# A change to a kernel

A Trainium2 kernel in Tile for eight cores. Each change is traced through the code before it is run; then its result is given, and at the end why.

## The inputs

From the reference program:

~~~python
D_MODEL = 1024
BATCH = 1
SEQ = 512
DEPTH = 2
HEAD_DIM = 64
FOX_HEADS = 8
NSA_HEADS = 8
NSA_KV_HEADS = 2
NSA_GROUP = NSA_HEADS // NSA_KV_HEADS
CMP_BLOCK = 32
CMP_STRIDE = 16
CMP_HIDDEN = 4 * HEAD_DIM
SEL_BLOCK = 64
SEL_TOPK = 16
WINDOW = 512
Q_BLOCK = 128
ROPE_THETA = 500000.0
ROPE_DIM = HEAD_DIM // 4
D_FF = 4 * D_MODEL
RMS_EPS = 1e-6
FORGET_BIAS_INIT = 3.0
FORCE_SCORE = 1e6
NEG_BIG = -1e30
FOX_W = FOX_HEADS * HEAD_DIM
NSA_W = NSA_HEADS * HEAD_DIM
KV_W = NSA_KV_HEADS * HEAD_DIM
SPLITS = (FOX_W, FOX_W, FOX_W, FOX_HEADS, NSA_W, 6 * KV_W, 3 * NSA_HEADS, D_MODEL, D_MODEL)
D_IN = sum(SPLITS)
kernel_name = 'hybrid_fox_nsa_block'
_drawn_inputs = setup_float32
def setup_float32(seed: int = 0) -> dict:
    key = jax.random.key(0)
    ks = jax.random.split(key, 17)
    f32 = jnp.float32
    nrm = lambda k, shape, fan_in: jax.random.normal(k, shape, f32) * fan_in ** -0.5
    return {
        'x': jax.random.normal(ks[0], (BATCH, SEQ, D_MODEL), f32),
        'norm_mix': 1.0 + 0.02 * jax.random.normal(ks[1], (DEPTH, D_MODEL), f32),
        'w_in': nrm(ks[2], (DEPTH, D_MODEL, D_IN), D_MODEL),
        'b_forget': FORGET_BIAS_INIT + 0.1 * jax.random.normal(ks[3], (DEPTH, FOX_HEADS), f32),
        'cmp_pos': 0.02 * jax.random.normal(ks[4], (DEPTH, 2, CMP_BLOCK, HEAD_DIM), f32),
        'cmp_w1': nrm(ks[5], (DEPTH, 2, CMP_BLOCK * HEAD_DIM, CMP_HIDDEN), CMP_BLOCK * HEAD_DIM),
        'cmp_b1': 0.02 * jax.random.normal(ks[6], (DEPTH, 2, CMP_HIDDEN), f32),
        'cmp_w2': nrm(ks[7], (DEPTH, 2, CMP_HIDDEN, HEAD_DIM), CMP_HIDDEN),
        'cmp_b2': 0.02 * jax.random.normal(ks[8], (DEPTH, 2, HEAD_DIM), f32),
        'w_o_fox': nrm(ks[9], (DEPTH, FOX_W, D_MODEL), FOX_W),
        'w_o_nsa': nrm(ks[10], (DEPTH, NSA_W, D_MODEL), NSA_W),
        'w_out': nrm(ks[11], (DEPTH, D_MODEL, D_MODEL), D_MODEL),
        'norm_mlp': 1.0 + 0.02 * jax.random.normal(ks[12], (DEPTH, D_MODEL), f32),
        'w_up': nrm(ks[13], (DEPTH, D_MODEL, D_FF), D_MODEL),
        'w_down': 0.5 * nrm(ks[14], (DEPTH, D_FF, D_MODEL), D_FF),
        'norm_final': 1.0 + 0.02 * jax.random.normal(ks[15], (D_MODEL,), f32),
    }
def setup_float32(seed=0):
    import zlib
    import numpy as np
    out = dict(_drawn_inputs(seed))
    spreads = {}
    factors = {'norm_mix': 6.233,
     'b_forget': 3.511,
     'cmp_pos': 8.0,
     'cmp_b1': 8.0,
     'cmp_b2': 7.141,
     'norm_mlp': 3.565,
     'norm_final': 2.855}
    for name, (base, spread) in spreads.items():
        noise = np.random.default_rng([zlib.crc32(name.encode()), seed]).standard_normal(out[name].shape)
        drawn = base * np.exp(spread * noise) if base else spread * noise
        out[name] = __import__('jax').numpy.asarray(drawn.astype(out[name].dtype))
    for name, factor in factors.items():
        out[name] = (out[name] * factor).astype(out[name].dtype)
    return out
def setup_inputs():
    return {k: jnp.asarray(v).astype(jnp.bfloat16) for k, v in setup_float32(0).items()}
~~~

## The kernel

This version passes the check below. Parts that the changes do not touch are left out, as marked.

~~~python
import numpy as np
from concourse import mybir, bass
BF = mybir.dt.bfloat16
F32 = mybir.dt.float32
F16 = mybir.dt.float16
FR = mybir.dt.float32r
AF = mybir.ActivationFunctionType
ALU = mybir.AluOpType
AX = mybir.AxisListType
T, D, DFF, L = 512, 1024, 4096, 2
NEG = -1e30
AXES = ("core_a", "core_b", "hbm")
def input_shard_spec():
    return {
        "b_forget": (None, AXES),
        "w_o_fox": (None, None, AXES),
        "w_o_nsa": (None, None, AXES),
        "w_out": (None, None, AXES),
        "w_up": (None, None, AXES),
        "w_down": (None, AXES, None),
    }
def _tables():
    p = np.arange(128)
    ident = np.eye(128, dtype=np.float32)
    mqk = np.where(p[None, :] > p[:, None], NEG, 0.0).astype(np.float32)
    mkq = mqk.T.copy()
    q = np.arange(512)
    n = np.arange(32)
    inval = (16 * n[None, :] + 31 > q[:, None]) | (n[None, :] > 30)
    mcq = np.where(inval, NEG, 0.0).astype(np.float32)
    mcq_t = mcq.reshape(4, 128, 32).transpose(1, 0, 2).reshape(128, 128)
    mcn = np.zeros((128, 512), np.float32)
    mcn[:32] = mcq.T
    tri = np.ones((128, 512), np.float32)
    tri[:, :128] = p[:, None] <= p[None, :]
    sel = np.zeros((128, 4), np.float32)
    sel[96:100] = np.eye(4)
    bfc = np.concatenate([ident, mqk, mkq, mcq_t, mcn, tri, sel], axis=1)
    inv = (500000.0 ** (-np.arange(8, dtype=np.float32) / 8)).astype(np.float32)
    ang = q[:, None].astype(np.float32) * inv[None, :]
    cos, sin = np.cos(ang), np.sin(ang)
    rt = np.concatenate([cos, cos, -sin, sin], axis=1)
    rt = rt.reshape(4, 128, 32).transpose(1, 0, 2).reshape(128, 128)
    angc = (np.arange(128) * 16 + 31).astype(np.float32)[:, None] * inv[None, :]
    rc = np.concatenate([np.cos(angc), np.cos(angc), -np.sin(angc), np.sin(angc)], axis=1)
    msk = np.zeros((128, 1), np.float32)
    msk[65] = 1.0
    fc = np.concatenate([ident, rt, rc, msk], axis=1).astype(np.float32)
    return bfc.astype(np.float32), fc
def kernel(tc, ins, outs):
    nc = tc.nc
# ... lines 52 to 57 left out
        bfc_d = nc.inline_tensor(bfc_np.astype(ml_dtypes.bfloat16), name="cbf")
    except ImportError:
        bfc_d = nc.inline_tensor(bfc_np, name="cbf")
    fc_d = nc.inline_tensor(fc_np, name="cf32")
    NB, NF = bfc_np.shape[1], fc_np.shape[1]
    def dep(a, b):
        tc.add_manual_dep(
            a.ins, b.ins.name,
            mybir.DependencyInfo(mybir.DependencyClass.Sync, mybir.DependencyReason.DATA),
            reason="pace loads",
        )
    with tc.sbuf_pool(name="sb", bufs=1) as sb, tc.sbuf_pool(name="wk", bufs=2) as wk, \
            tc.psum_pool(name="ps", bufs=8) as pp:
        def S(shape, dt=BF, name=None):
            return sb.tile(shape, dt, name=name)
        def ps(shape=(128, 512), dt=F32):
            return pp.tile(list(shape), dt, name="b", tag="b", bufs=5)
        def pso(shape):
            return pp.tile(list(shape), F32, name="o", tag="o", bufs=3)
        cb = S([128, NB], BF, "cb")
        cf = S([128, NF], F32, "cf")
        p_all = [S([128, 8, 256], BF, f"p_all{h}") for h in range(2)]
        x5_all = [[S([128, 8, 260], F16, f"x5_all{l}{h}") for h in range(2)] for l in range(2)]
        x_tok = [p_all[t // 2][:].rearrange("p a b -> p (a b)")[:, 1024 * (t % 2):1024 * (t % 2) + 1024] for t in range(4)]
        xv = ins["x"][0].rearrange("(t p) d -> p t d", p=128)
        for t in range(4):
            nc.sync.dma_start(out=x_tok[t], in_=xv[:, t])
        nc.sync.dma_start(out=cb[:], in_=bfc_d[:, :])
        nc.scalar.dma_start(out=cf[:], in_=fc_d[:, :])
        ident = cb[:, 0:128]
        mqk = cb[:, 128:256]
        mkq = cb[:, 256:384]
        mcq = cb[:, 384:512].rearrange("p (t n) -> p t n", t=4)
        tri4 = cb[:, 1024:1536]
        sel = cb[:, 1536:1540]
        identf = cf[:, 0:128]
        rt = cf[:, 128:256].rearrange("p (t r) -> p t r", t=4)
        rc = cf[:, 256:288]
        msk = cf[:, 288:289]
        ones = S([128, 128], BF, "ones")
        nc.vector.memset(ones[:], 1.0)
        onesf = S([128, 128], F32, "onesf")
        nc.vector.memset(onesf[:], 1.0)
        mhalf = S([128, 4], F32, "mhalf")
        nc.vector.memset(mhalf[:], -0.5)
        gfull = S([128, 8], F32, "gfull")
        gsl = S([128, 4], F32, "gsl")
        grow = S([8, 128], BF, "grow")
        nc.scalar.dma_start(out=grow[:], in_=ins["norm_mix"][0].rearrange("(k p) -> k p", p=128))
        W = []
        loads = [[], []]
        KV = 2056
        def load_layer(l):
            w = {}
            win = ins["w_in"][l].rearrange("(k p) c -> p k c", p=128)
            w["ta"] = S([128, 8, 388], BF, f"wta{l}")
            w["fk"] = S([128, 8, 256], BF, f"wfk{l}")
            w["g"] = S([128, 8, 256], BF, f"wg{l}")
# ... lines 116 to 123 left out
            w["b2"] = S([32, 2, 64], BF, f"b2_{l}")
            w["bf"] = S([128, 1], BF, f"bf{l}")
            grp = pid // 4
            sub = pid % 4
            def ld(o, i):
                loads[l].append(nc.sync.dma_start(out=o, in_=i))
            def kv(i):
                return win[:, :, bass.ds(grp * 64 + (KV + 128 * i), 64)]
            def hd(base):
                return win[:, :, bass.ds(pid * 64 + base, 64)]
            ld(w["fk"][:, :, 128:192], kv(0))
            ld(w["fk"][:, :, 192:256], kv(1))
            ld(w["fk"][:, :, 0:64], hd(0))
            ld(w["fk"][:, :, 64:128], hd(512))
            for i, src in enumerate((hd(1544), kv(2), kv(4), kv(3), hd(1024), kv(5))):
                ld(w["ta"][:, :, 64 * i:64 * i + 64], src)
            ld(w["ta"][:, :, 384:385], win[:, :, bass.ds(pid + 1536, 1)])
            ld(w["ta"][:, :, 385:388], win[:, :, bass.ds(pid * 3 + 2824, 3)])
            ld(w["bf"][:], ins["b_forget"][l:l + 1, :].broadcast_to([128, 1]))
            for j in range(2):
                w1v = ins["cmp_w1"][l, j].rearrange("(s d) h -> d s h", d=64)
                js = slice(64 * j, 64 * j + 64)
                ld(w["w1"][js], w1v[:, :, bass.ds(sub * 64, 64)])
                ld(w["pos"][:, js], ins["cmp_pos"][l, j])
                ld(w["b1"][js], ins["cmp_b1"][l, j, bass.ds(sub * 64, 64)].rearrange("(p o) -> p o", o=1))
                ld(w["w2"][js], ins["cmp_w2"][l, j, bass.ds(sub * 64, 64), :])
                ld(w["b2"][:, j], ins["cmp_b2"][l, j:j + 1, :].broadcast_to([32, 64]))
            for i in range(2):
                ld(w["g"][:, :, 128 * i:128 * i + 128], win[:, :, bass.ds(pid * 128 + (2848 + 1024 * i), 128)])
# ... lines 153 to 166 left out
        for i, (nm, l) in enumerate((("norm_mlp", 0), ("norm_mix", 1), ("norm_mlp", 1), ("norm_final", None))):
# ... lines 168 to 174 left out
        Kf = [S([128, 256], FR, f"Kf{h}") for h in range(2)]
# ... lines 176 to 179 left out
        V = [S([128, 3, 65], F16, f"V{t}") for t in range(4)]
        Vc = S([32, 65], F16, "Vc")
        sgx = S([128, 4, 4], F32, "sgx")
# ... lines 183 to 198 left out
        identr = S([128, 128], FR, "identr")
# ... lines 200 to 220 left out
        def own_slices():
            pgs = ps((128, 4))
            nc.tensor.matmul(pgs[:], lhsT=grs[:], rhs=ident[0:4, 0:4], start=True, stop=True)
            nc.vector.tensor_copy(out=gsl[:], in_=pgs[:])
            xs = [None, None]
            for h in range(2):
                pt = ps((128, 256), BF)
                for t in range(2):
                    nc.tensor.transpose(pt[:, 128 * t:128 * t + 128], xsl[:, 2 * h + t], ident)
                xs[h] = wk.tile([128, 256], F32, name=f"xs{h}", bufs=2)
                nc.vector.tensor_copy(out=xs[h][:], in_=pt[:])
            return xs
        def rstd_of(ssq, n, nm):
            r = wk.tile([128, n], F32, name=nm)
            re = wk.tile([128, n], F32, name=nm + "e")
            nc.vector.tensor_scalar(out=re[:], in0=ssq, scalar1=1.0 / 1024, scalar2=1e-6, op0=ALU.mult, op1=ALU.add)
            nc.gpsimd.tensor_tensor(out=r[:], in0=re[:], in1=mhalf[:, 0:n], op=ALU.pow)
            return r
        def row_bcast(r, h, nm, bufs=1):
            rb = wk.tile([128, 256], F32, name=nm, bufs=bufs)
            pb = ps((128, 256))
            for t in range(2):
                dg = wk.tile([128, 128], F32, name="dg")
                nc.vector.tensor_scalar(out=dg[:], in0=identf, scalar1=r[:, t:t + 1], scalar2=None, op0=ALU.mult)
                nc.tensor.matmul(pb[:, 128 * t:128 * t + 128], lhsT=onesf[:], rhs=dg[:], start=True, stop=True)
            nc.scalar.copy(out=rb[:], in_=pb[:])
            return rb
        def recv_rstd(xa, nm):
            sm = wk.tile([128, 2], F32, name=nm + "s")
            v = xa[:, :, 256:260].bitcast(F32)
            nc.vector.tensor_reduce(out=sm[:], in_=v.rearrange("p r t -> p t r"), axis=AX.X, op=ALU.add)
            return rstd_of(sm[:], 2, nm)
        def payload(x_new, gcol, nm):
            pay = wk.tile([128, 260], F16, name=nm)
            sq = wk.tile([128, 256], BF, name="payq")
            nc.scalar.activation(out=sq[:], in_=x_new[:], func=AF.Square)
            nc.vector.tensor_scalar(out=pay[:, 0:256], in0=x_new[:], scalar1=gcol, scalar2=None, op0=ALU.mult)
            pq = ps((128, 2))
            for t in range(2):
                nc.tensor.matmul(pq[:, t:t + 1], lhsT=sq[:, 128 * t:128 * t + 128], rhs=ones[:, 0:1], start=True, stop=True)
            nc.vector.tensor_copy(out=pay[:, 256:260].bitcast(F32), in_=pq[:])
            return pay
        GR = [list(range(8))]
        AGP = "R p f -> S p R f"
        A2AP = "R p S f -> S p R f"
        def layer(l, cc, sems, xk, rstd, xs):
            w = W[l]
            def ag(dst, src, i):
                U = mybir.dt.uint32
                inc = cc.remote_dma_broadcast_einops(dst[:].bitcast(U), src.bitcast(U), remote_sem=sems[i], repeat=AGP)
                cc.wait_inc(sems[i], inc, acquire=[dst[:]])
            marks = {}
            wd = w
            b1f = wk.tile([128, 1], F32, name="b1f")
            def pos_bias():
                ppos = ps((128, 32), BF)
                nc.tensor.transpose(ppos[:], w["pos"][:], ident[0:32, 0:32])
                posT = wk.tile([128, 32], BF, name="posT", bufs=1)
                nc.vector.tensor_copy(out=posT[:], in_=ppos[:])
                hp = [ps((128, 1)), ps((128, 1))]
                for s in range(32):
                    for j in range(2):
                        js = slice(64 * j, 64 * j + 64)
                        nc.tensor.matmul(hp[j][js], lhsT=w["w1"][js, s], rhs=posT[js, s:s + 1], start=(s == 0), stop=(s == 31))
                for j in range(2):
                    js = slice(64 * j, 64 * j + 64)
                    nc.vector.tensor_tensor(out=b1f[js], in0=hp[j][js], in1=w["b1"][js], op=ALU.add)
            fg = wk.tile([128, 4, 4], F32, name="fg")
            kcv = wk.tile([128, 512], F16, name="kcv", bufs=1)
            rb = [None, None]
            qkn = [wk.tile([128, 2, 3, 64], FR, name=f"qkn{h}", bufs=1) for h in range(2)]
            pfk = [None, None]
            def fk_mm(h):
                pfk[h] = ps((128, 2, 256))
                for i in (1, 0):
                    for k in range(8):
                        nc.tensor.matmul(pfk[h][:, i], lhsT=w["fk"][:, k, 128 * i:128 * i + 128], rhs=xk(h, k), start=(k == 0), stop=(k == 7))
            def fk_evac(h):
                hc = slice(256 * h, 256 * h + 256)
                nc.vector.tensor_tensor(out=kcv[:, hc], in0=pfk[h][:, 1], in1=rb[h][:], op=ALU.mult)
                nc.vector.scalar_tensor_tensor(out=Qf[h][0:64], in0=pfk[h][0:64, 0], scalar=0.125, in1=rb[h][0:64], op0=ALU.mult, op1=ALU.mult)
                nc.vector.tensor_tensor(out=Kf[h][0:64], in0=pfk[h][64:128, 0], in1=rb[h][64:128], op=ALU.mult)
            def ta_mm(h):
                pa = []
                for t in range(2):
                    p = ps((128, 388))
                    for k in range(8):
                        nc.tensor.matmul(p[:], lhsT=xk(h, k)[:, 128 * t:128 * t + 128], rhs=w["ta"][:, k], start=(k == 0), stop=(k == 7))
                    pa.append(p)
                return pa
            def ta_evac(h, pa):
                for t in range(2):
                    tt = 2 * h + t
                    r = rstd[h][:, t:t + 1]
                    nc.vector.tensor_scalar(out=qkn[h][:, t].rearrange("p a b -> p (a b)"), in0=pa[t][:, 0:192], scalar1=r, scalar2=None, op0=ALU.mult)
                    nc.scalar.activation(out=V[tt][:, :, 0:64], in_=pa[t][:, 192:384].rearrange("p (a b) -> p a b", a=3), func=AF.Copy, scale=r)
                    nc.scalar.activation(out=fg[:, tt], in_=pa[t][:, 384:388], func=AF.Copy, scale=r)
                c4 = rt[:, 2 * h:2 * h + 2, :].unsqueeze(2)
                q = qkn[h]
                ra = wk.tile([128, 2, 3, 16], F32, name="ra")
                rbb = wk.tile([128, 2, 3, 16], F32, name="rbb")
                nc.vector.tensor_tensor(out=ra[:], in0=q[:, :, :, 0:16], in1=c4[:, :, :, 0:16].broadcast_to([128, 2, 3, 16]), op=ALU.mult)
                nc.vector.tensor_tensor(out=rbb[:, :, :, 0:8], in0=q[:, :, :, 8:16], in1=c4[:, :, :, 16:24].broadcast_to([128, 2, 3, 8]), op=ALU.mult)
                nc.vector.tensor_tensor(out=rbb[:, :, :, 8:16], in0=q[:, :, :, 0:8], in1=c4[:, :, :, 24:32].broadcast_to([128, 2, 3, 8]), op=ALU.mult)
                nc.vector.tensor_tensor(out=q[:, :, :, 0:16], in0=ra[:], in1=rbb[:], op=ALU.add)
            def nsa_tr(h):
                pT = ps((128, 2, 256))
                for t in range(2):
                    ts = slice(128 * t, 128 * t + 128)
                    nc.tensor.matmul(pT[:, 0, ts], lhsT=qkn[h][:, t, 0:2].rearrange("p a b -> p (a b)"), rhs=identr[:], start=True, stop=True)
                    nc.tensor.matmul(pT[0:64, 1, ts], lhsT=qkn[h][:, t, 2], rhs=identr[:], start=True, stop=True)
                nc.scalar.mul(out=Qn[h][0:64], in_=pT[0:64, 0], mul=0.125)
                nc.vector.tensor_copy(out=Ks[h][0:64], in_=pT[64:128, 0])
                nc.scalar.copy(out=Kw[h][0:64], in_=pT[0:64, 1])
            lfn = wk.tile([128, 4, 2, 2], BF, name="lfn")
            def forget():
                bfz = wk.tile([128, 1], F32, name="bfz")
                z = wk.tile([128, 4], F32, name="z")
                za = wk.tile([128, 4], F32, name="za")
                zl = wk.tile([128, 4], F32, name="zl")
                zr = wk.tile([128, 4], F32, name="zr")
                nc.gpsimd.tensor_copy(out=bfz[:], in_=w["bf"][:])
                nc.vector.tensor_scalar(out=z[:], in0=fg[:, :, 0], scalar1=bfz[:], scalar2=None, op0=ALU.add)
                nc.vector.scalar_tensor_tensor(out=za[:], in0=z[:], scalar=-1.0, in1=z[:], op0=ALU.mult, op1=ALU.max)
                tg_ = wk.tile([128, 4, 3], F32, name="tgs")
                nc.scalar.activation(out=tg_[:], in_=fg[:, :, 1:4], func=AF.Tanh, scale=0.5)
                nc.scalar.activation(out=zl[:], in_=za[:], func=AF.Exp, scale=-1.0)
                nc.scalar.activation(out=zl[:], in_=zl[:], func=AF.Ln, bias=1.0)
                nc.vector.tensor_scalar(out=zr[:], in0=z[:], scalar1=-1.0, scalar2=0.0, op0=ALU.mult, op1=ALU.max)
                for i, gi in ((0, 1), (2, 2), (3, 0)):
                    nc.vector.tensor_scalar(out=sgx[:, :, i], in0=tg_[:, :, gi], scalar1=0.5, scalar2=0.5, op0=ALU.mult, op1=ALU.add)
                nc.vector.tensor_tensor(out=zl[:], in0=zl[:], in1=zr[:], op=ALU.add)
                zlb = zl[:].unsqueeze(2).broadcast_to([128, 4, 2])
                nc.vector.tensor_copy(out=lfn[:, :, 0, :], in_=zlb)
                nc.vector.tensor_tensor(out=lfn[:, :, 1, :], in0=zlb, in1=lfn[:, :, 0, :], op=ALU.subtract)
            def cumsum():
                pc = ps((128, 512))
                for j in range(4):
                    for e in range(2):
                        nc.tensor.matmul(pc[64:66, 128 * j:512], lhsT=lfn[:, j, e, :], rhs=tri4[:, 0:512 - 128 * j],
                                         start=(j == 0 and e == 0), stop=(j == 3 and e == 1))
                chi = wk.tile([128, 512], FR, name="chi", bufs=1)
                nc.vector.tensor_scalar(out=chi[64:66, :], in0=pc[64:66, :], scalar1=msk[64:66, :], scalar2=None, op0=ALU.mult)
                for h in range(2):
                    hc = slice(256 * h, 256 * h + 256)
                    nc.vector.tensor_tensor(out=Kf[h][64:66, :], in0=pc[64:66, hc], in1=chi[64:66, hc], op=ALU.subtract)
            def cmp_mlp():
                hh = [ps((128, 31)), ps((128, 31))]
                for s in range(32):
                    for j in range(2):
                        js = slice(64 * j, 64 * j + 64)
                        nc.tensor.matmul(hh[j][js], lhsT=w["w1"][js, s], rhs=kcv[js, bass.ds(s, 31, step=16)], start=(s == 0), stop=(s == 31))
                u = wk.tile([128, 31], F32, name="u")
                u2 = wk.tile([128, 31], F32, name="u2")
                hg = wk.tile([128, 31], F16, name="hg")
                for j in range(2):
                    js = slice(64 * j, 64 * j + 64)
                    nc.vector.tensor_scalar(out=u[js], in0=hh[j][js], scalar1=b1f[js], scalar2=None, op0=ALU.add)
                nc.vector.tensor_tensor(out=u2[:], in0=u[:], in1=u[:], op=ALU.mult)
                nc.vector.tensor_scalar(out=u2[:], in0=u2[:], scalar1=0.044715, scalar2=1.0, op0=ALU.mult, op1=ALU.add)
                nc.vector.tensor_tensor(out=u2[:], in0=u2[:], in1=u[:], op=ALU.mult)
                nc.scalar.activation(out=u2[:], in_=u2[:], func=AF.Tanh, scale=0.7978845608028654)
                nc.vector.scalar_tensor_tensor(out=hg[:], in0=u2[:], scalar=1.0, in1=u[:], op0=ALU.add, op1=ALU.mult)
                return hg
            def cmp_send(hg):
                pk = [ps((32, 64)), ps((32, 64))]
                cpay = wk.tile([32, 128], F32, name="cpay", bufs=1)
                for j in range(2):
                    js = slice(64 * j, 64 * j + 64)
                    nc.tensor.matmul(pk[j][0:31], lhsT=hg[js], rhs=w["w2"][js], start=True, stop=True)
                nc.vector.tensor_scalar(out=cpay[0:31, 0:64], in0=pk[0][0:31], scalar1=0.5, scalar2=None, op0=ALU.mult)
                nc.scalar.mul(out=cpay[0:31, 64:128], in_=pk[1][0:31], mul=0.5)
                inc = cc.remote_dma_broadcast_einops(c_all[0:31], cpay[0:31], remote_sem=sems[10], repeat=AGP)
                cc.wait_inc(sems[10], inc, acquire=[c_all[0:31]])
            def cmp_keys():
                csum = wk.tile([32, 128], F32, name="csum", bufs=1)
                nc.vector.tensor_reduce(out=csum[0:31], in_=c_all[0:31, bass.ds(vgrp * 4, 4), :].rearrange("p r d -> p d r"), axis=AX.X, op=ALU.add)
                kct = wk.tile([32, 64], F32, name="kct", bufs=1)
                kra = wk.tile([32, 16], F32, name="kra")
                krb = wk.tile([32, 16], F32, name="krb")
                nc.vector.tensor_tensor(out=kct[0:31], in0=csum[0:31, 0:64], in1=w["b2"][0:31, 0], op=ALU.add)
                nc.vector.tensor_tensor(out=kra[0:31], in0=kct[0:31, 0:16], in1=rc[0:31, 0:16], op=ALU.mult)
                nc.vector.tensor_tensor(out=krb[0:31, 0:8], in0=kct[0:31, 8:16], in1=rc[0:31, 16:24], op=ALU.mult)
                nc.vector.tensor_tensor(out=krb[0:31, 8:16], in0=kct[0:31, 0:8], in1=rc[0:31, 24:32], op=ALU.mult)
                nc.vector.tensor_tensor(out=kct[0:31, 0:16], in0=kra[0:31], in1=krb[0:31], op=ALU.add)
                nc.vector.tensor_tensor(out=Vc[0:31, 0:64], in0=csum[0:31, 64:128], in1=w["b2"][0:31, 1], op=ALU.add)
                pkc = ps((64, 32))
                nc.tensor.matmul(pkc[:, 0:31], lhsT=kct[0:31, :], rhs=identf[0:31, 0:31], start=True, stop=True)
                nc.scalar.copy(out=Kc[:, 0:31], in_=pkc[:, 0:31])
            def cmp_attn():
                sc = ps((128, 4, 32))
                for i in range(4):
                    nc.tensor.matmul(sc[:, i], lhsT=Qn[i // 2][0:64, 128 * (i % 2):128 * (i % 2) + 128], rhs=Kc[:], start=True, stop=True)
                sm = wk.tile([128, 4, 32], F32, name="sm", bufs=1)
                mc = wk.tile([128, 4], F32, name="mc")
                nc.vector.tensor_tensor(out=sm[:], in0=sc[:], in1=mcq, op=ALU.add)
                nc.vector.tensor_reduce(out=mc[:], in_=sm[:], axis=AX.X, op=ALU.max)
                nc.vector.tensor_scalar(out=mc[:], in0=mc[:], scalar1=-1e20, scalar2=None, op0=ALU.max)
                nc.vector.tensor_tensor(out=sm[:], in0=sm[:], in1=mc[:].unsqueeze(2).broadcast_to([128, 4, 32]), op=ALU.subtract)
                pcb = wk.tile([128, 4, 32], BF, name="pcb", bufs=1)
                nc.scalar.activation(out=pcb[:], in_=sm[:], func=AF.Exp)
                pct = ps((32, 4, 128), BF)
                for i in range(4):
                    nc.tensor.transpose(pct[:, i], pcb[:, i], ident)
                pcs = wk.tile([32, 4, 128], BF, name="pcs", bufs=1)
                nc.vector.tensor_copy(out=pcs[:], in_=pct[:])
                poc = pso((128, 4, 65))
                for i in range(4):
                    nc.tensor.matmul(poc[:, i], lhsT=pcs[0:31, i], rhs=Vc[0:31, :], start=True, stop=True)
                rlc = wk.tile([128, 4], F32, name="rlc")
                nc.vector.tensor_scalar(out=rlc[:], in0=poc[:, :, 64], scalar1=1e-30, scalar2=None, op0=ALU.max)
                nc.vector.reciprocal(out=rlc[:], in_=rlc[:])
                nc.vector.tensor_tensor(out=rlc[:], in0=rlc[:], in1=sgx[:, :, 3], op=ALU.mult)
                nc.vector.tensor_tensor(out=otc[:, :, 0], in0=poc[:, :, 0:64], in1=rlc[:].unsqueeze(2).broadcast_to([128, 4, 64]), op=ALU.mult)
            HD = ((Qn, Ks, 64), (Qf, Kf, 66), (Qn, Kw, 64))
            def max_mm(dst, a, h, t):
                Q, K, kr = HD[a]
                i = 2 * h + t
                lt = Q[h][0:kr, 128 * t:128 * t + 128]
                for g in range(h + 1):
                    n = 256 if g < h else 128 * (t + 1)
                    nc.tensor.matmul(dst[:, 256 * g:256 * g + n], lhsT=lt, rhs=K[g][0:kr, 0:n], start=True, stop=(g < h))
                nc.tensor.matmul(dst[:, 128 * i:128 * i + 128], lhsT=ident, rhs=mqk, start=False, stop=True)
            def max_pass(h, heads):
                n = len(heads)
                mx = wk.tile([128, 2, n], F32, name=f"mx{n}")
                for t in range(2):
                    wd_ = 128 * (2 * h + t + 1)
                    if n * wd_ <= 512:
                        pm = ps((128, n, wd_))
                        for e, a in enumerate(heads):
                            max_mm(pm[:, e], a, h, t)
                        nc.vector.tensor_reduce(out=mx[:, t], in_=pm[:], axis=AX.X, op=ALU.max)
                    else:
                        for e, a in enumerate(heads):
                            pm = ps((128, wd_))
                            max_mm(pm, a, h, t)
                            nc.vector.tensor_reduce(out=mx[:, t, e:e + 1], in_=pm[:], axis=AX.X, op=ALU.max)
                mn = wk.tile([128, 2, n], BF, name=f"mn{n}")
                nc.vector.tensor_scalar(out=mn[:], in0=mx[:], scalar1=-1.0, scalar2=None, op0=ALU.mult)
                return mn
            def max_rows(h, heads, mn):
                n = len(heads)
                pmr = ps((128, 256))
                for t in range(2):
                    nc.tensor.matmul(pmr[96:96 + n, 128 * t:128 * t + 128], lhsT=mn[:, t], rhs=ident, start=True, stop=True)
                Q = HD[heads[0]][0]
                nc.scalar.copy(out=Q[h][96:96 + n, :], in_=pmr[96:96 + n, :])
            po = [pso((128, 2, 3, 65)) for h in range(2)]
            def st(h, a):
                Q, K, _ = HD[a]
                blk = {}
                if h:
                    pS = ps((128, 2, 256))
                    p0 = wk.tile([128, 2, 256], BF, name="pt0", bufs=3)
                    for j in range(2):
                        nc.tensor.matmul(pS[:, j], lhsT=K[0][0:100, 128 * j:128 * j + 128], rhs=Q[1][0:100, :], start=True, stop=True)
                        for t in range(2):
                            blk[t, j] = p0[:, j, 128 * t:128 * t + 128]
                    nc.scalar.activation(out=p0[:], in_=pS[:], func=AF.Exp)
                pS = ps((128, 3, 128))
                p1 = wk.tile([128, 3, 128], BF, name="pt1", bufs=4)
                nc.tensor.matmul(pS[:, 0:2], lhsT=K[h][0:100, 0:128], rhs=Q[h][0:100, :], start=True, stop=False)
                nc.tensor.matmul(pS[:, 0], lhsT=ident, rhs=mkq, start=False, stop=True)
                nc.tensor.matmul(pS[:, 2], lhsT=K[h][0:100, 128:256], rhs=Q[h][0:100, 128:256], start=True, stop=False)
                nc.tensor.matmul(pS[:, 2], lhsT=ident, rhs=mkq, start=False, stop=True)
                nc.scalar.activation(out=p1[:], in_=pS[:], func=AF.Exp)
                blk[0, 2 * h] = p1[:, 0]
                blk[1, 2 * h] = p1[:, 1]
                blk[1, 2 * h + 1] = p1[:, 2]
                return blk
            def av(h, a, blk):
                for t in range(2):
                    i = 2 * h + t
                    for j in range(i + 1):
                        mm = nc.tensor.matmul(po[h][:, t, a], lhsT=blk[t, j], rhs=V[j][:, a], start=(j == 0), stop=(j == i))
                return mm
            def combine(h):
                rl = wk.tile([128, 2, 3], F32, name="rl")
                nc.vector.reciprocal(out=rl[:], in_=po[h][:, :, :, 64])
                nc.vector.tensor_tensor(out=rl[:], in0=rl[:], in1=sgx[:, 2 * h:2 * h + 2, 0:3], op=ALU.mult)
                ot = ots[h]
                nc.vector.tensor_tensor(out=ot[:, :, 0:3], in0=po[h][:, :, :, 0:64], in1=rl[:].unsqueeze(3).broadcast_to([128, 2, 3, 64]), op=ALU.mult)
                return ot
            def o_send(h, ot):
                pT = ps((128, 256))
                for t in range(2):
                    ts = slice(128 * t, 128 * t + 128)
                    for i, o in enumerate((ot[:, t, 0:2], ot[:, t, 2:4], otc[:, 2 * h + t])):
                        nc.tensor.matmul(pT[:, ts], lhsT=o.rearrange("p a b -> p (a b)"), rhs=ident16[:], start=(i == 0), stop=(i == 2))
                oT = wk.tile([128, 256], F16, name="oT")
                nc.scalar.copy(out=oT[:], in_=pT[:])
                ag(o_all[h], oT[:], h)
            NS, FX = (0, 2), (1,)
            if l:
                pos_bias()
            fk_mm(0)
            rb[0] = row_bcast(rstd[0], 0, "rb0")
            pa0 = ta_mm(0)
            fk_evac(0)
            ta_evac(0, pa0)
            fk_mm(1)
            rb[1] = row_bcast(rstd[1], 1, "rb1")
            fk_evac(1)
            nsa_tr(0)
            pa1 = ta_mm(1)
            ta_evac(1, pa1)
            if not l:
                pos_bias()
            hg = cmp_mlp()
            mn = max_pass(0, NS)
            nsa_tr(1)
            cmp_send(hg)
            max_rows(0, NS, mn)
            bw0, bs0 = st(0, 0), st(0, 2)
            forget()
            mn = max_pass(1, NS)
            cumsum()
            av(0, 0, bw0)
            av(0, 2, bs0)
            max_rows(1, NS, mn)
            mnf0 = max_pass(0, FX)
            bw1, bs1 = st(1, 0), st(1, 2)
            max_rows(0, FX, mnf0)
            mnf1 = max_pass(1, FX)
            bf0 = st(0, 1)
            max_rows(1, FX, mnf1)
            av(1, 0, bw1)
            av(1, 2, bs1)
            cmp_keys()
            marks["pace"] = av(0, 1, bf0)
            bf1 = st(1, 1)
            cmp_attn()
            ot0 = combine(0)
            av(1, 1, bf1)
            o_send(0, ot0)
            ot1 = combine(1)
            o_send(1, ot1)
            if l == 0:
                xs = own_slices()
            tg = [[None, None], [None, None]]
            for h in range(2):
                for i in range(2):
                    pg = ps((128, 256))
                    for k in range(8):
                        nc.tensor.matmul(pg[:], lhsT=w["g"][:, k, 128 * i:128 * i + 128], rhs=xk(h, k), start=(k == 0), stop=(k == 7))
                    zt = wk.tile([128, 256], F32, name="zt", tag="t2", bufs=1)
                    nc.vector.tensor_tensor(out=zt[:], in0=pg[:], in1=rb[h][:], op=ALU.mult)
                    tg[h][i] = wk.tile([128, 256], F16, name=f"tg{h}{i}", bufs=1)
                    nc.scalar.activation(out=tg[h][i][:], in_=zt[:], func=AF.Tanh, scale=0.5)
            for h in range(2):
# ... lines 572 to 576 left out
                m1 = wk.tile([128, 256], F32, name="m1", bufs=1)
                m2 = wk.tile([128, 256], F32, name="t2", bufs=1)
                mixed = wk.tile([128, 256], F16, name="mixed")
# ... lines 580 to 584 left out
            for h in range(2):
# ... lines 586 to 588 left out
                x1[h] = wk.tile([128, 256], F32, name=f"x1{h}", bufs=1)
# ... lines 590 to 593 left out
            for h in range(2):
                hid = wk.tile([128, 4, 256], BF, name="hid")
                for c2 in range(2):
# ... lines 597 to 600 left out
                    rl_ = wk.tile([128, 2, 256], F16, name="rl_", bufs=1)
# ... lines 602 to 604 left out
                part = wk.tile([128, 8, 256], BF, name="part", tag="part")
# ... lines 606 to 618 left out
                r3q = wk.tile([128, 2], F32, name="r3q")
# ... lines 620 to 622 left out
            for h in range(2):
# ... lines 624 to 626 left out
                t2 = wk.tile([128, 256], F32, name="t2", bufs=1)
                nc.vector.tensor_tensor(out=t2[:], in0=pz[:], in1=rb2[h][:], op=ALU.mult)
                x2[h] = wk.tile([128, 256], F32, name=f"xs{h}", bufs=2)
# ... lines 630 to 635 left out
        rstd = [r0[:, 0:2], r0[:, 2:4]]
        def shared(l):
            v = [c_all[0:31]]
            for h in range(2):
                v += [o_all[h][:], m_all[h][:], x3_all[h][:], p_all[h][:], x5_all[l][h][:]]
            return v
# ... lines 642 to 647 left out
        for h in range(2):
            for t in range(2):
# ... lines 650 to 653 left out
                ob = wk.tile([128, 1024], BF, name="ob", tag="part")
# ... lines 655 to 659 left out
~~~

## The check

Each version is built for the chip and then run in the instruction-level simulator with its race detector on. The run must end, and the outputs must be finite and agree with the reference within bounds. A version can fail by a data race, a semaphore race, a deadlock, NaN or inf, wrong values, a read of memory that it has not written, or a refusal by the build. The simulator fills memory that was never written with NaN and refuses most reads of bytes that still belong to an earlier tile. Tile gives a tile its slot at its first write; tiles of one tag take their slots in the order in which the code first writes them, while other ready work may be reordered; a deadlock over slots is found when the kernel is built.

## Change 1, to the kernel above

~~~diff
--- before.py
+++ after.py
@@ -29,13 +29,10 @@
     inval = (16 * n[None, :] + 31 > q[:, None]) | (n[None, :] > 30)
     mcq = np.where(inval, NEG, 0.0).astype(np.float32)
     mcq_t = mcq.reshape(4, 128, 32).transpose(1, 0, 2).reshape(128, 128)
-    mcn = np.zeros((128, 512), np.float32)
-    mcn[:32] = mcq.T
-    tri = np.ones((128, 512), np.float32)
-    tri[:, :128] = p[:, None] <= p[None, :]
+    tri = (p[:, None] <= p[None, :]).astype(np.float32)
     sel = np.zeros((128, 4), np.float32)
     sel[96:100] = np.eye(4)
-    bfc = np.concatenate([ident, mqk, mkq, mcq_t, mcn, tri, sel], axis=1)
+    bfc = np.concatenate([ident, mqk, mkq, mcq_t, tri, sel], axis=1)
     inv = (500000.0 ** (-np.arange(8, dtype=np.float32) / 8)).astype(np.float32)
     ang = q[:, None].astype(np.float32) * inv[None, :]
     cos, sin = np.cos(ang), np.sin(ang)
@@ -71,9 +68,9 @@
         def S(shape, dt=BF, name=None):
             return sb.tile(shape, dt, name=name)
         def ps(shape=(128, 512), dt=F32):
-            return pp.tile(list(shape), dt, name="b", tag="b", bufs=5)
+            return pp.tile(list(shape), dt, name="b", tag="b", bufs=6)
         def pso(shape):
-            return pp.tile(list(shape), F32, name="o", tag="o", bufs=3)
+            return pp.tile(list(shape), F32, name="o", tag="o", bufs=2)
         cb = S([128, NB], BF, "cb")
         cf = S([128, NF], F32, "cf")
         p_all = [S([128, 8, 256], BF, f"p_all{h}") for h in range(2)]
@@ -82,14 +79,14 @@
         xv = ins["x"][0].rearrange("(t p) d -> p t d", p=128)
         for t in range(4):
             nc.sync.dma_start(out=x_tok[t], in_=xv[:, t])
-        nc.sync.dma_start(out=cb[:], in_=bfc_d[:, :])
-        nc.scalar.dma_start(out=cf[:], in_=fc_d[:, :])
+            if t == 0:
+                nc.scalar.dma_start(out=cb[:], in_=bfc_d[:, :])
         ident = cb[:, 0:128]
         mqk = cb[:, 128:256]
         mkq = cb[:, 256:384]
         mcq = cb[:, 384:512].rearrange("p (t n) -> p t n", t=4)
-        tri4 = cb[:, 1024:1536]
-        sel = cb[:, 1536:1540]
+        tri = cb[:, 512:640]
+        sel = cb[:, 640:644]
         identf = cf[:, 0:128]
         rt = cf[:, 128:256].rearrange("p (t r) -> p t r", t=4)
         rc = cf[:, 256:288]
@@ -103,7 +100,7 @@
         gfull = S([128, 8], F32, "gfull")
         gsl = S([128, 4], F32, "gsl")
         grow = S([8, 128], BF, "grow")
-        nc.scalar.dma_start(out=grow[:], in_=ins["norm_mix"][0].rearrange("(k p) -> k p", p=128))
+        grow_dma = nc.scalar.dma_start(out=grow[:], in_=ins["norm_mix"][0].rearrange("(k p) -> k p", p=128))
         W = []
         loads = [[], []]
         KV = 2056
@@ -135,6 +132,8 @@
             ld(w["fk"][:, :, 192:256], kv(1))
             ld(w["fk"][:, :, 0:64], hd(0))
             ld(w["fk"][:, :, 64:128], hd(512))
+            if l == 0:
+                nc.sync.dma_start(out=cf[:], in_=fc_d[:, :])
             for i, src in enumerate((hd(1544), kv(2), kv(4), kv(3), hd(1024), kv(5))):
                 ld(w["ta"][:, :, 64 * i:64 * i + 64], src)
             ld(w["ta"][:, :, 384:385], win[:, :, bass.ds(pid + 1536, 1)])
@@ -300,21 +299,16 @@
                 nc.vector.tensor_tensor(out=kcv[:, hc], in0=pfk[h][:, 1], in1=rb[h][:], op=ALU.mult)
                 nc.vector.scalar_tensor_tensor(out=Qf[h][0:64], in0=pfk[h][0:64, 0], scalar=0.125, in1=rb[h][0:64], op0=ALU.mult, op1=ALU.mult)
                 nc.vector.tensor_tensor(out=Kf[h][0:64], in0=pfk[h][64:128, 0], in1=rb[h][64:128], op=ALU.mult)
-            def ta_mm(h):
-                pa = []
-                for t in range(2):
-                    p = ps((128, 388))
-                    for k in range(8):
-                        nc.tensor.matmul(p[:], lhsT=xk(h, k)[:, 128 * t:128 * t + 128], rhs=w["ta"][:, k], start=(k == 0), stop=(k == 7))
-                    pa.append(p)
-                return pa
-            def ta_evac(h, pa):
-                for t in range(2):
-                    tt = 2 * h + t
-                    r = rstd[h][:, t:t + 1]
-                    nc.vector.tensor_scalar(out=qkn[h][:, t].rearrange("p a b -> p (a b)"), in0=pa[t][:, 0:192], scalar1=r, scalar2=None, op0=ALU.mult)
-                    nc.scalar.activation(out=V[tt][:, :, 0:64], in_=pa[t][:, 192:384].rearrange("p (a b) -> p a b", a=3), func=AF.Copy, scale=r)
-                    nc.scalar.activation(out=fg[:, tt], in_=pa[t][:, 384:388], func=AF.Copy, scale=r)
+            def ta_mm(h, t):
+                p = ps((128, 388))
+                for k in range(8):
+                    nc.tensor.matmul(p[:], lhsT=xk(h, k)[:, 128 * t:128 * t + 128], rhs=w["ta"][:, k], start=(k == 0), stop=(k == 7))
+                tt = 2 * h + t
+                r = rstd[h][:, t:t + 1]
+                nc.vector.tensor_scalar(out=qkn[h][:, t].rearrange("p a b -> p (a b)"), in0=p[:, 0:192], scalar1=r, scalar2=None, op0=ALU.mult)
+                nc.scalar.activation(out=fg[:, tt], in_=p[:, 384:388], func=AF.Copy, scale=r)
+                nc.scalar.activation(out=V[tt][:, :, 0:64], in_=p[:, 192:384].rearrange("p (a b) -> p a b", a=3), func=AF.Copy, scale=r)
+            def rope(h):
                 c4 = rt[:, 2 * h:2 * h + 2, :].unsqueeze(2)
                 q = qkn[h]
                 ra = wk.tile([128, 2, 3, 16], F32, name="ra")
@@ -332,38 +326,47 @@
                 nc.scalar.mul(out=Qn[h][0:64], in_=pT[0:64, 0], mul=0.125)
                 nc.vector.tensor_copy(out=Ks[h][0:64], in_=pT[64:128, 0])
                 nc.scalar.copy(out=Kw[h][0:64], in_=pT[0:64, 1])
-            lfn = wk.tile([128, 4, 2, 2], BF, name="lfn")
+            lfn = wk.tile([128, 2, 4], BF, name="lfn")
             def forget():
+                g = nc.gpsimd
+                T = lambda nm: wk.tile([128, 4], F32, name=nm)
                 bfz = wk.tile([128, 1], F32, name="bfz")
-                z = wk.tile([128, 4], F32, name="z")
-                za = wk.tile([128, 4], F32, name="za")
-                zl = wk.tile([128, 4], F32, name="zl")
-                zr = wk.tile([128, 4], F32, name="zr")
-                nc.gpsimd.tensor_copy(out=bfz[:], in_=w["bf"][:])
-                nc.vector.tensor_scalar(out=z[:], in0=fg[:, :, 0], scalar1=bfz[:], scalar2=None, op0=ALU.add)
-                nc.vector.scalar_tensor_tensor(out=za[:], in0=z[:], scalar=-1.0, in1=z[:], op0=ALU.mult, op1=ALU.max)
+                z, za, t_, y, zr, zl = T("z"), T("za"), T("zt_"), T("zy"), T("zr"), T("zl")
+                g.tensor_copy(out=bfz[:], in_=w["bf"][:])
+                g.tensor_scalar(out=z[:], in0=fg[:, :, 0], scalar1=bfz[:], scalar2=None, op0=ALU.add)
                 tg_ = wk.tile([128, 4, 3], F32, name="tgs")
+                nc.scalar.activation(out=za[:], in_=z[:], func=AF.Abs)
+                nc.scalar.activation(out=t_[:], in_=za[:], func=AF.Exp, scale=-1.0)
+                g.tensor_scalar(out=y[:], in0=t_[:], scalar1=-0.26, scalar2=0.95, op0=ALU.mult, op1=ALU.add)
+                g.tensor_tensor(out=y[:], in0=y[:], in1=t_[:], op=ALU.mult)
+                g.tensor_scalar(out=t_[:], in0=t_[:], scalar1=1.0, scalar2=None, op0=ALU.add)
+                for it in range(2):
+                    ey = T("zey")
+                    nc.scalar.activation(out=ey[:], in_=y[:], func=AF.Exp, scale=-1.0)
+                    g.tensor_scalar(out=y[:], in0=y[:], scalar1=-1.0, scalar2=None, op0=ALU.add)
+                    g.tensor_tensor(out=ey[:], in0=t_[:], in1=ey[:], op=ALU.mult)
+                    g.tensor_tensor(out=y[:], in0=y[:], in1=ey[:], op=ALU.add)
+                g.tensor_scalar(out=zr[:], in0=z[:], scalar1=-1.0, scalar2=0.0, op0=ALU.mult, op1=ALU.max)
+                g.tensor_tensor(out=zl[:], in0=y[:], in1=zr[:], op=ALU.add)
+                g.tensor_copy(out=lfn[:, 0], in_=zl[:])
+                g.tensor_tensor(out=lfn[:, 1], in0=zl[:], in1=lfn[:, 0], op=ALU.subtract)
                 nc.scalar.activation(out=tg_[:], in_=fg[:, :, 1:4], func=AF.Tanh, scale=0.5)
-                nc.scalar.activation(out=zl[:], in_=za[:], func=AF.Exp, scale=-1.0)
-                nc.scalar.activation(out=zl[:], in_=zl[:], func=AF.Ln, bias=1.0)
-                nc.vector.tensor_scalar(out=zr[:], in0=z[:], scalar1=-1.0, scalar2=0.0, op0=ALU.mult, op1=ALU.max)
                 for i, gi in ((0, 1), (2, 2), (3, 0)):
-                    nc.vector.tensor_scalar(out=sgx[:, :, i], in0=tg_[:, :, gi], scalar1=0.5, scalar2=0.5, op0=ALU.mult, op1=ALU.add)
-                nc.vector.tensor_tensor(out=zl[:], in0=zl[:], in1=zr[:], op=ALU.add)
-                zlb = zl[:].unsqueeze(2).broadcast_to([128, 4, 2])
-                nc.vector.tensor_copy(out=lfn[:, :, 0, :], in_=zlb)
-                nc.vector.tensor_tensor(out=lfn[:, :, 1, :], in0=zlb, in1=lfn[:, :, 0, :], op=ALU.subtract)
+                    g.tensor_scalar(out=sgx[:, :, i], in0=tg_[:, :, gi], scalar1=0.5, scalar2=0.5, op0=ALU.mult, op1=ALU.add)
             def cumsum():
-                pc = ps((128, 512))
+                pc = ps((128, 4))
+                for e in range(2):
+                    nc.tensor.matmul(pc[:], lhsT=tri, rhs=lfn[:, e], start=(e == 0), stop=False)
+                    for j in range(1, 4):
+                        nc.tensor.matmul(pc[:, j:4], lhsT=ones[:], rhs=lfn[:, e, 0:4 - j], start=False, stop=(e == 1 and j == 3))
+                chl = wk.tile([128, 4, 2], FR, name="chl")
+                nc.vector.tensor_copy(out=chl[:, :, 0], in_=pc[:])
+                nc.vector.tensor_tensor(out=chl[:, :, 1], in0=pc[:], in1=chl[:, :, 0], op=ALU.subtract)
+                pr = ps((128, 512))
                 for j in range(4):
-                    for e in range(2):
-                        nc.tensor.matmul(pc[64:66, 128 * j:512], lhsT=lfn[:, j, e, :], rhs=tri4[:, 0:512 - 128 * j],
-                                         start=(j == 0 and e == 0), stop=(j == 3 and e == 1))
-                chi = wk.tile([128, 512], FR, name="chi", bufs=1)
-                nc.vector.tensor_scalar(out=chi[64:66, :], in0=pc[64:66, :], scalar1=msk[64:66, :], scalar2=None, op0=ALU.mult)
+                    nc.tensor.matmul(pr[64:66, 128 * j:128 * j + 128], lhsT=chl[:, j], rhs=identr[:], start=True, stop=True)
                 for h in range(2):
-                    hc = slice(256 * h, 256 * h + 256)
-                    nc.vector.tensor_tensor(out=Kf[h][64:66, :], in0=pc[64:66, hc], in1=chi[64:66, hc], op=ALU.subtract)
+                    nc.scalar.copy(out=Kf[h][64:66, :], in_=pr[64:66, 256 * h:256 * h + 256])
             def cmp_mlp():
                 hh = [ps((128, 31)), ps((128, 31))]
                 for s in range(32):
@@ -398,12 +401,12 @@
                 kct = wk.tile([32, 64], F32, name="kct", bufs=1)
                 kra = wk.tile([32, 16], F32, name="kra")
                 krb = wk.tile([32, 16], F32, name="krb")
-                nc.vector.tensor_tensor(out=kct[0:31], in0=csum[0:31, 0:64], in1=w["b2"][0:31, 0], op=ALU.add)
-                nc.vector.tensor_tensor(out=kra[0:31], in0=kct[0:31, 0:16], in1=rc[0:31, 0:16], op=ALU.mult)
-                nc.vector.tensor_tensor(out=krb[0:31, 0:8], in0=kct[0:31, 8:16], in1=rc[0:31, 16:24], op=ALU.mult)
-                nc.vector.tensor_tensor(out=krb[0:31, 8:16], in0=kct[0:31, 0:8], in1=rc[0:31, 24:32], op=ALU.mult)
-                nc.vector.tensor_tensor(out=kct[0:31, 0:16], in0=kra[0:31], in1=krb[0:31], op=ALU.add)
-                nc.vector.tensor_tensor(out=Vc[0:31, 0:64], in0=csum[0:31, 64:128], in1=w["b2"][0:31, 1], op=ALU.add)
+                nc.gpsimd.tensor_tensor(out=kct[0:31], in0=csum[0:31, 0:64], in1=w["b2"][0:31, 0], op=ALU.add)
+                nc.gpsimd.tensor_tensor(out=kra[0:31], in0=kct[0:31, 0:16], in1=rc[0:31, 0:16], op=ALU.mult)
+                nc.gpsimd.tensor_tensor(out=krb[0:31, 0:8], in0=kct[0:31, 8:16], in1=rc[0:31, 16:24], op=ALU.mult)
+                nc.gpsimd.tensor_tensor(out=krb[0:31, 8:16], in0=kct[0:31, 0:8], in1=rc[0:31, 24:32], op=ALU.mult)
+                nc.gpsimd.tensor_tensor(out=kct[0:31, 0:16], in0=kra[0:31], in1=krb[0:31], op=ALU.add)
+                nc.gpsimd.tensor_tensor(out=Vc[0:31, 0:64], in0=csum[0:31, 64:128], in1=w["b2"][0:31, 1], op=ALU.add)
                 pkc = ps((64, 32))
                 nc.tensor.matmul(pkc[:, 0:31], lhsT=kct[0:31, :], rhs=identf[0:31, 0:31], start=True, stop=True)
                 nc.scalar.copy(out=Kc[:, 0:31], in_=pkc[:, 0:31])
@@ -424,7 +427,7 @@
                     nc.tensor.transpose(pct[:, i], pcb[:, i], ident)
                 pcs = wk.tile([32, 4, 128], BF, name="pcs", bufs=1)
                 nc.vector.tensor_copy(out=pcs[:], in_=pct[:])
-                poc = pso((128, 4, 65))
+                poc = ps((128, 4, 65))
                 for i in range(4):
                     nc.tensor.matmul(poc[:, i], lhsT=pcs[0:31, i], rhs=Vc[0:31, :], start=True, stop=True)
                 rlc = wk.tile([128, 4], F32, name="rlc")
@@ -459,13 +462,16 @@
                 mn = wk.tile([128, 2, n], BF, name=f"mn{n}")
                 nc.vector.tensor_scalar(out=mn[:], in0=mx[:], scalar1=-1.0, scalar2=None, op0=ALU.mult)
                 return mn
-            def max_rows(h, heads, mn):
+            def max_rows(h, heads, mn, eng=None):
                 n = len(heads)
                 pmr = ps((128, 256))
                 for t in range(2):
                     nc.tensor.matmul(pmr[96:96 + n, 128 * t:128 * t + 128], lhsT=mn[:, t], rhs=ident, start=True, stop=True)
                 Q = HD[heads[0]][0]
-                nc.scalar.copy(out=Q[h][96:96 + n, :], in_=pmr[96:96 + n, :])
+                if eng is None:
+                    nc.scalar.copy(out=Q[h][96:96 + n, :], in_=pmr[96:96 + n, :])
+                else:
+                    eng.tensor_copy(out=Q[h][96:96 + n, :], in_=pmr[96:96 + n, :])
             po = [pso((128, 2, 3, 65)) for h in range(2)]
             def st(h, a):
                 Q, K, _ = HD[a]
@@ -514,46 +520,48 @@
             NS, FX = (0, 2), (1,)
             if l:
                 pos_bias()
+            rb[0] = row_bcast(rstd[0], 0, "rb0")
+            rb[1] = row_bcast(rstd[1], 1, "rb1")
             fk_mm(0)
-            rb[0] = row_bcast(rstd[0], 0, "rb0")
-            pa0 = ta_mm(0)
             fk_evac(0)
-            ta_evac(0, pa0)
+            ta_mm(0, 0)
+            ta_mm(0, 1)
+            rope(0)
             fk_mm(1)
-            rb[1] = row_bcast(rstd[1], 1, "rb1")
             fk_evac(1)
             nsa_tr(0)
-            pa1 = ta_mm(1)
-            ta_evac(1, pa1)
+            ta_mm(1, 0)
             if not l:
                 pos_bias()
+            mn = max_pass(0, NS)
+            ta_mm(1, 1)
+            rope(1)
+            forget()
             hg = cmp_mlp()
-            mn = max_pass(0, NS)
             nsa_tr(1)
+            max_rows(0, NS, mn)
             cmp_send(hg)
-            max_rows(0, NS, mn)
-            bw0, bs0 = st(0, 0), st(0, 2)
-            forget()
+            bs0, bw0 = st(0, 0), st(0, 2)
             mn = max_pass(1, NS)
             cumsum()
-            av(0, 0, bw0)
-            av(0, 2, bs0)
-            max_rows(1, NS, mn)
-            mnf0 = max_pass(0, FX)
-            bw1, bs1 = st(1, 0), st(1, 2)
-            max_rows(0, FX, mnf0)
-            mnf1 = max_pass(1, FX)
+            mf0 = max_pass(0, FX)
+            max_rows(1, NS, mn, nc.vector)
+            av(0, 0, bs0)
+            av(0, 2, bw0)
+            mf1 = max_pass(1, FX)
+            max_rows(0, FX, mf0, nc.vector)
+            bs1, bw1 = st(1, 0), st(1, 2)
+            cmp_keys()
+            max_rows(1, FX, mf1, nc.vector)
             bf0 = st(0, 1)
-            max_rows(1, FX, mnf1)
-            av(1, 0, bw1)
-            av(1, 2, bs1)
-            cmp_keys()
-            marks["pace"] = av(0, 1, bf0)
+            av(1, 0, bs1)
+            av(1, 2, bw1)
+            cmp_attn()
+            av(0, 1, bf0)
             bf1 = st(1, 1)
-            cmp_attn()
             ot0 = combine(0)
+            o_send(0, ot0)
             av(1, 1, bf1)
-            o_send(0, ot0)
             ot1 = combine(1)
             o_send(1, ot1)
             if l == 0:
~~~

### Trace

1. The diff in order.
 - `_tables`: drops `mcn`, narrows `tri` to 128 columns.
 - Pools: tag "b" 5 to 6 slots, tag "o" 3 to 2.
 - Loads: `cb` moves to the scalar queue, `cf` into `load_layer(0)`; slices `tri`, `sel` re-based; the name `grow_dma` is added.
 - `ta_mm`/`ta_evac` become `ta_mm(h, t)` and `rope(h)`.
 - `lfn` becomes [128,2,4]; `forget` moves to GpSimd with a Newton logarithm.
 - `cumsum` uses `pc` (128,4), `chl` FR, `pr` (128,512).
 - `cmp_keys` arithmetic goes to GpSimd; `poc` goes to tag "b".
 - `max_rows` gains `eng`; the main sequence is reordered; `marks["pace"]` is no longer set.

2. Constant offsets. The four leading blocks give 4*128 = 512; `tri` is 512:640, `sel` 640:644, and NB follows the array. Printed readers of the old 512:1024 block: none.

3. The `cf` load. It is issued inside `load_layer` for l == 0. Printed readers are `identf` in `row_bcast` and `cmp_keys`, `rt` in `rope` and `rc` in `cmp_keys`, all called inside `layer`, which takes `w = W[l]` and so follows the load. The call of `load_layer` and the filling of `identr` are left out, so their order is not judged. Tile orders the printed readers behind the DMA.

4. PSUM space and slots. 6 + 2 = 8 banks, the limit. Tag "o" has two tiles per layer in print, `po[0]` and `po[1]`, since `poc` left; each needs 2*3*65*4 = 1560 bytes, under 2048. `poc` is 4*65*4 = 1040 bytes. Does tag "b" stall on itself? The widest printed stretch is `pos_bias` (ppos, two hp), `max_pass`, and `cmp_mlp` with two `hh`. Every "b" tile is drained by an operation written soon after it and depending only on earlier tiles. `fk_mm(0)` is drained by `fk_evac(0)` after both `row_bcast` calls, so `rb` is ready. No cycle appears.

5. SBUF slots. `pt1` has four: st(0,0), st(0,2), st(1,0), st(1,2) fill them; st(0,1) takes the first, whose reader av(0,0) is already written; st(1,1) takes the second, read by av(0,2). `pt0` has three and three users per layer. `mn2` has one value live at a time in written order, `mn1` two. The names `bs0`/`bw0` are swapped, but `av(0, 0, bs0)` still matches `st(0, 0)`.

6. Order of producers. `max_pass(0, NS)` follows `nsa_tr(0)`, so Qn[0], Ks[0], Kw[0] exist. `forget` follows `ta_mm(1,1)`, which writes the last fg slice, tt = 3. `cumsum` precedes `max_pass(0, FX)`, so Kf rows 64:66 are written. `cmp_attn` reads `sgx[:, :, 3]`, set in `forget`. `o_send(0)` follows `cmp_attn` and `combine(0)`. The `cmp_keys` wait on sems[10] sits behind each core's own `cmp_send`.

7. `forget` arithmetic. With t = exp(-|z|), y0 = t(0.95 - 0.26t); at t = 1 that is 0.69 against 0.6931, at t = 0.1 0.0924 against 0.0953. The loop forms ey = exp(-y), y - 1, (1+t)ey, and their sum: a Newton step for log(1+t). An error of 0.003 falls to about 4e-6, then to nothing. `t_` becomes 1+t only after both uses of t. The lambda `T` is local. All GpSimd operands (`fg`, `bfz`, `sgx`, `lfn`) are SBUF, so the PSUM ban on GpSimd is kept. In `cmp_keys` `csum`, `rc`, `b2`, `Vc` are SBUF too. Both Pool chains stay within the same partitions from instruction to instruction, so the Q7 cores do not read one another's rows.

8. `cumsum` first half. e = 0: `lhsT=tri, rhs=lfn[:, 0]` with start over all four columns; j = 1 adds blocks 0..2 to columns 1..3; j = 3 adds block 0 to column 3. e = 1 repeats with start False onto set bits. Column t holds the within-block prefix plus all previous blocks. `stop` lands on column 3 only; the Trainium skill (PSUM) says last_mm has no observable effect on hardware.

9. `cumsum` second half. `chl[:, :, 0]` is the FR-rounded sum, `chl[:, :, 1]` the remainder; transposed, rows 64 and 65 match the old hi and lo rows. Values agree. Is the transposing matmul legal? `nc.tensor.matmul(pr[64:66, 128 * j:128 * j + 128], lhsT=chl[:, j], rhs=identr[:], ...)`: both operands are float32r, K = 128, M = 2, output start partition 64.

10. The Trainium skill (TensorE) says the output's start partition is the column tile, so this matmul asks for column tile 64. The Trainium skill (PSUM) says float32r matmuls force col_grp = 0xf, that is all four column strips. A full-width column group and an output that starts at partition 64 contradict each other: columns 0-127 from partition 64 would run past partition 127. The removed form used BF operands for `pc[64:66]`. Other printed matmuls at nonzero partitions are `hp[1]`, `hh[1]` (lhsT `w["w1"]`; its dtype is in left-out lines, its movers BF and F16) and `pmr[96:...]` (BF). The printed FR matmuls, `nsa_tr`, write `pT[:, 0]` and `pT[0:64, 1]` from partition 0. So this is the one float32r matmul placed off column 0. It is a builder-side operand rule; first trip j = 0, middle j = 2 and last j = 3 are all alike.

11. Remaining places. `max_rows` with `nc.vector` copies PSUM 96:96+n to the same SBUF partitions, one PSUM input, legal. `nc.scalar.copy` from `pr[64:66]` to `Kf[h][64:66]` is legal. `marks["pace"]` is no longer written; any reader is in left-out lines and is not guessed at. `grow_dma` has no printed reader and harms nothing.

12. Weighing. Slots, values, order and GpSimd operands close. The open fault is the float32r matmul into `pr[64:66]`, met at build on every schedule if the placement is rejected. The Trainium skill gives the forced column group but no explicit refusal message, so some chance of passing remains. The forecast is a refusal by the build at that matmul.

Verdict before the run: the build refuses it (chance of passing: 36 in 100).

### Result

The version passed the check.

## Why change 1 passed

A near version was refused by the build:

~~~text
AssertionError: tensor_scalar on nc.gpsimd: op0=abs_max and op1=bypass must each be one of bypass, add, subtract, mult, max, min, is_equal, is_gt, is_ge, is_le, is_lt, the Pool engine's TENSOR_SCALAR op set (neuron-cc: NCC_IXCG966 "Instruction engine check failed (Pool)"; a bit-vector op pair is a Vector-engine-only form there, NCC_IBIR766). not_equal and the bit-vector ops run on nc.vector.tensor_scalar; divide, pow, mod and abs_max on neither engine's tensor_scalar
~~~

From that version to this one:

~~~diff
--- before.py
+++ after.py
@@ -335,18 +335,17 @@
                 g.tensor_copy(out=bfz[:], in_=w["bf"][:])
                 g.tensor_scalar(out=z[:], in0=fg[:, :, 0], scalar1=bfz[:], scalar2=None, op0=ALU.add)
-                g.tensor_scalar(out=za[:], in0=z[:], scalar1=0.0, scalar2=None, op0=ALU.abs_max)
                 tg_ = wk.tile([128, 4, 3], F32, name="tgs")
+                nc.scalar.activation(out=za[:], in_=z[:], func=AF.Abs)
                 nc.scalar.activation(out=t_[:], in_=za[:], func=AF.Exp, scale=-1.0)
-                g.tensor_scalar(out=y[:], in0=t_[:], scalar1=0.6931471805599453, scalar2=None, op0=ALU.mult)
+                g.tensor_scalar(out=y[:], in0=t_[:], scalar1=-0.26, scalar2=0.95, op0=ALU.mult, op1=ALU.add)
+                g.tensor_tensor(out=y[:], in0=y[:], in1=t_[:], op=ALU.mult)
                 g.tensor_scalar(out=t_[:], in0=t_[:], scalar1=1.0, scalar2=None, op0=ALU.add)
+                for it in range(2):
+                    ey = T("zey")
+                    nc.scalar.activation(out=ey[:], in_=y[:], func=AF.Exp, scale=-1.0)
+                    g.tensor_scalar(out=y[:], in0=y[:], scalar1=-1.0, scalar2=None, op0=ALU.add)
+                    g.tensor_tensor(out=ey[:], in0=t_[:], in1=ey[:], op=ALU.mult)
+                    g.tensor_tensor(out=y[:], in0=y[:], in1=ey[:], op=ALU.add)
                 g.tensor_scalar(out=zr[:], in0=z[:], scalar1=-1.0, scalar2=0.0, op0=ALU.mult, op1=ALU.max)
-                for it in range(2):
-                    ey, num, den = T("zey"), T("zn"), T("zd")
-                    nc.scalar.activation(out=ey[:], in_=y[:], func=AF.Exp)
-                    g.tensor_tensor(out=num[:], in0=t_[:], in1=ey[:], op=ALU.subtract)
-                    g.tensor_tensor(out=den[:], in0=t_[:], in1=ey[:], op=ALU.add)
-                    g.tensor_tensor(out=num[:], in0=num[:], in1=den[:], op=ALU.divide)
-                    g.tensor_scalar(out=num[:], in0=num[:], scalar1=2.0, scalar2=None, op0=ALU.mult)
-                    g.tensor_tensor(out=y[:], in0=y[:], in1=num[:], op=ALU.add)
                 g.tensor_tensor(out=zl[:], in0=y[:], in1=zr[:], op=ALU.add)
                 g.tensor_copy(out=lfn[:, 0], in_=zl[:])
~~~

The riskiest place was the Pool chain in `forget`, because GpSimd's `tensor_scalar` takes only a listed set of ALU ops. The near version wrote `g.tensor_scalar(out=za[:], in0=z[:], scalar1=0.0, scalar2=None, op0=ALU.abs_max)`. The message refuses exactly that: op0=abs_max lies outside the Pool engine's TENSOR_SCALAR set. That rule comes from the message, which adds that abs_max runs on neither engine's tensor_scalar, so the Vector engine would not have taken it either.

The passing version takes the absolute value on ScalarE, `nc.scalar.activation(out=za[:], in_=z[:], func=AF.Abs)`, and every remaining `g.tensor_scalar` uses only mult, add and max, all in the listed set. Its `g.tensor_tensor` calls use mult, add and subtract, and the build accepted them. The near version also had a `tensor_tensor` with `ALU.divide`; its message does not speak of that form.

The values hold too. y0 = t(0.95 - 0.26t) is within about 0.003 of log(1+t) at t = 1 and t = 0.1, and is furthest off, by about 0.007, near t = 0.7. Each pass computes y - 1 + (1+t)exp(-y), a Newton step whose error is about half the square, so two passes leave at most about 3e-10 before fp32 rounding and the error of ScalarE's `Exp` table, for every t in (0, 1].

The float32r matmul into `pr[64:66]` was built and ran in the simulator; it was not run on a chip.

The trace in hindsight. Step 10 went wrong, and step 12 rested on it. It took the statement that float32r matmuls "force" col_grp=0xf and concluded that "columns 0-127 from partition 64 would run past partition 127". The PSUM page makes that statement about has_written clearing, and says that silicon followed the written quadrants, not col_grp. It gives no ban on a float32r output at partition 64, and the TensorE page allows output starts at 0/32/64/96. A forced mask was turned into a refusal without any rule on these pages that states one; M = 2 from partition 64 writes only 64 and 65. The step's list of printed FR matmuls also left out those that read `Kf` in `max_mm` and `st`; these write from partition 0, so `pr[64:66]` is still the only one placed elsewhere.

Step 7 had the Newton step right but tried the starting fit at two points only, and it checked the GpSimd operands for PSUM and for partitions, not the ops. It never listed the ALU ops of each `g.tensor_scalar`, which was the place where the near version failed. The printed ops mult, add and max would have closed it. Its "about 4e-6, then to nothing" holds for an error of 0.003 and an exact exp; from the largest error, about 0.007 near t = 0.7, the passes would with an exact exp leave about 2.5e-5 and then about 3e-10, which is still negligible.

To carry over. When elementwise work moves to GpSimd, check each op0 and op1 against the Pool engine's op set for that instruction, as well as the operands' memory. A mask mentioned for has_written clearing is not by itself a placement ban.
